# A change to a kernel

A Trainium2 kernel in raw Bass for eight cores. Each change is traced through the code before it is run; then its result is given, and at the end why.

## The inputs

From the reference program:

~~~python
D_MODEL = 1024
BATCH = 1
SEQ = 1024
DEPTH = 2
DEC_BATCH = 8
DEC_SEQ = 4
PAST_LEN = 2048
PAGE_SIZE = 128
D_MIX = D_MODEL
D_A = D_MIX // 2
HEAD_A = 64
N_HEADS_A = D_A // HEAD_A
LORA_W = 64
LORA_A = 64
LORA_G = 128
D_A_PROJ = 3 * D_A + LORA_W + LORA_A + LORA_G
SPLITS_A = (D_A, 2 * D_A, 3 * D_A, 3 * D_A + LORA_W, 3 * D_A + LORA_W + LORA_A)
D_B = D_MIX - D_A
S5_GROUP = 16
N_GROUPS_B = D_B // S5_GROUP
S5_STATE = 64
D_IN_AB = D_A_PROJ + D_B
HEAD_C = 128
HALF_C = HEAD_C // 2
N_HEADS_C = D_MIX // HEAD_C
SCALE_C = HALF_C ** -0.5
Q_BLOCK = 128
D_FF = 4 * D_MODEL
RMS_EPS = 1e-6
GN_EPS = 64e-5
DECAY_SCALE = math.exp(-0.5)
LAMBDA_INIT = 0.8 - 0.6 * math.exp(-0.3 * 1)
NEG_INF = -1e30
F32 = jnp.float32
kernel_name = 'hybrid_rwkv7_s5_diffattn_decoder_step'
~~~

The reference program's inputs, by name, type and shape, before any split over the cores:

~~~text
x_prompt: float32 [1, 1024, 1024]
x_sample: float32 [8, 4, 1024]
state_shift: float32 [8, 1792]
state_wkv: float32 [8, 8, 64, 64]
state_ssm_re: float32 [8, 32, 64]
state_ssm_im: float32 [8, 32, 64]
cache_k: float32 [160, 128, 8, 128]
cache_v: float32 [160, 128, 8, 128]
page_table: int32 [8, 16]
c_prompt: float32 [1, 1024]
c_sample: float32 [8, 1024]
norm_mix: float32 [2, 1024]
norm_mlp: float32 [2, 1024]
norm_f: float32 [1024]
w_ada: float32 [2, 1024, 6144]
b_ada: float32 [2, 6144]
w_out: float32 [2, 1024, 1024]
w_up: float32 [2, 1024, 4096]
w_down: float32 [2, 4096, 1024]
w_in_ab: float32 [1024, 2304]
rwkv_mu: float32 [1792]
rwkv_w0: float32 [512]
rwkv_w_up: float32 [64, 512]
rwkv_a0: float32 [512]
rwkv_a_up: float32 [64, 512]
rwkv_g_up: float32 [128, 512]
rwkv_k_k: float32 [512]
rwkv_k_a: float32 [512]
rwkv_r_k: float32 [8, 64]
rwkv_lnx_w: float32 [512]
rwkv_lnx_b: float32 [512]
s5_lam_re: float32 [32, 64]
s5_lam_im: float32 [32, 64]
s5_log_dt: float32 [32]
s5_b_re: float32 [32, 64, 16]
s5_b_im: float32 [32, 64, 16]
s5_c_re: float32 [32, 16, 64]
s5_c_im: float32 [32, 16, 64]
s5_d: float32 [32, 16]
s5_w_glu: float32 [512, 512]
s5_b_glu: float32 [512]
diff_w_qkv: float32 [1024, 3072]
diff_lq1: float32 [64]
diff_lk1: float32 [64]
diff_lq2: float32 [64]
diff_lk2: float32 [64]
diff_subln: float32 [128]
~~~

## The kernel

This version passes the check below. Parts that the changes do not touch are left out, as marked.

~~~python
import math
from contextlib import ExitStack
import numpy as np
import concourse.bass as bass
from concourse import mybir
F32 = mybir.dt.float32
I32 = mybir.dt.int32
F32R = mybir.dt.float32r
ALU = mybir.AluOpType
ACT = mybir.ActivationFunctionType
AX = mybir.AxisListType
P = 128
D = 1024
KT = D // P
CORES = 8
TP, NB, TS = 1024, 1, 4
NS = NB * TS
T = TP + NS
ND = NB + 1
# ... lines 20 to 29 left out
N_G, G_CH = 32, 16
# ... lines 31 to 34 left out
UW = P + 2 * NB
# ... lines 36 to 46 left out
for _name, _rows in (("norm_mix", 16), ("norm_mlp", 16), ("norm_f", 8), ("rwkv_mu", 14), ("rwkv_w0", 4),
                     ("rwkv_a0", 4), ("rwkv_k_k", 4), ("rwkv_k_a", 4), ("rwkv_r_k", 4), ("rwkv_lnx_w", 4),
                     ("rwkv_lnx_b", 4), ("s5_b_glu", 4), ("diff_subln", 1)):
    VEC[_name] = (sum(n for _, n in VEC.values()), _rows)
N_VEC = sum(n for _, n in VEC.values())
SH_M, SC_M, G_M, SH_F, SC_F, G_F = range(0, 48, 8)
N_ADA, ADA_FIRST = 48, 8
ADA_PAIR, ADA_S5_FIRST, ADA_S5_LAST = 6, 5, 3
ADA_S5 = range(N_ADA - ADA_S5_FIRST - ADA_S5_LAST, N_ADA)
AT_IN = ADA_FIRST
AT_U0 = AT_IN + 1 + 2 * N_PAIR + ADA_S5[0] - ADA_FIRST
AT_U = (AT_U0, AT_U0 + 3)
AT_ADA_S5 = [AT_U0 + 1, AT_U0 + 2] + [AT_U0 + 4 + i for i in range(len(ADA_S5) - 2)]
# ... lines 60 to 68 left out
def ada_batch(j):
    first = ADA_FIRST + j * ADA_PAIR
    return range(first, first + ADA_PAIR if j < N_PAIR - 1 else ADA_S5[0])
# ... lines 72 to 80 left out
def at_ada(n):
    if n in ADA_S5:
        return AT_ADA_S5[n - ADA_S5[0]]
    return n if n < ADA_FIRST else AT["ada", n]
# ... lines 85 to 95 left out
    before = [i for i in range(n) if slot_of(i) == slot_of(n)]
    last = before[-1] if before else None
    if n >= SPLIT_END and last < AT_OUT[0]:
        last = SPLIT_END - 1
    return last
def weight_stream(w):
# ... lines 102 to 118 left out
    u, late = dense(w_in, 0, 1792, 2), [ada[n] for n in ADA_S5]
# ... lines 120 to 125 left out
KIND = {step: kind for kind, steps in {
    "start": "step masks gain keep consts cond_sig silu vecs_turned cond_turned condT lam_dots lam_exps xin_turned xin_copied "
             "mod_sums mod_copied mod_turned mod_biased",
# ... lines 129 to 142 left out
    "s5": "scanned paired perm_made shift_turned shout_ready u_done u_copied s5_turned crow_turned crow_copied ut_turned ut_copied toeplitz by_used etx_turned rotated tm_made us_turned us_saved ut_zero "
          "etx_copied ety_turned ety_copied left h_states y_done gelu_done y_turned y_copied s5_states_turned "
          "sfin_rows d_rows dt_exp angles s5_funcs powers input_powers glu_sig glu_used",
# ... lines 146 to 151 left out
class Ledger:
# ... lines 153 to 159 left out
    def sig(self, engine, *steps, by=1):
        name = f"{engine}_{KIND.get(steps[0][0], steps[0][0])}"
# ... lines 162 to 165 left out
    def when(self, *step):
        if self.known is None:
            return self.sem("first_build"), 1
        name, value = self.known[step]
        return self.sem(name), value
    def own(self, engine, step):
        name = f"{engine}_{KIND.get(step[0], step[0])}"
# ... lines 173 to 191 left out
S5_ROWS = ("LOGDT", "LI", "DT", "AR", "AI", "MAG8", "FR", "FI", "C1", "S1", "A4R", "A4I", "P8C", "P8S", "LR", "DC",
           "TH", "W1", "W2", "W3", "W4")
U64, UI64, U16, NUI64, L16, L32, L64 = range(7)
U4, UI4, U4B, NUI4, L4 = range(5)
U_HALF = L8 + 1
U_UNITS = 2 * U_HALF
# ... lines 198 to 204 stand in the diff
N_HALF, HALF_SLOTS, PREP_LEAD, N_PREP = N_PAIR * TP // HW, 4 * TILE_LAG, 12, 10
POST = dict(zip((7, 8, 9, 10, 11, 19, 20, 21, 22, 23),
                ("mean", "center", "square", "var", "spread", "log", "exp", "norm", "gate", "out")))
POST_LAST = dict(enumerate(POST.values(), 7))
S_TM, S_D2, S_D4, S_D8, S_F, S_L1, S_L2, S_M1, S_M2, S_XY, S_ZQ, S_C0, S_C1 = range(N_STAGE)
N16 = N_PAIR * TS
# ... lines 211 to 230 left out
        first, last = (period * j if j else -PREP_LEAD), period * (j + 1) - 2 * ADA_PAIR - 1
# ... lines 232 to 246 left out
    bank, before, last, u = {}, {}, {6: None, 7: None}, 0
# ... lines 248 to 257 left out
def unit_free(unit):
    if unit is None:
        return ("mod_biased", ADA_FIRST - 1)
    return ("mod_biased", unit[1]) if unit[0] == "ada" else ("z_copied" if unit[0] == "z" else "lwa_made", unit[1], unit[2])
# ... lines 262 to 269 left out
class Memory:
    def __init__(self, nc, ctx):
# ... lines 272 to 292 left out
        self.ident, self.mean1, self.bd1 = (sb(n, [P, P]) for n in ("ident", "mean1", "bd1"))
# ... lines 294 to 302 left out
        self.shiftT = sb("shiftT", [P, ZT, NB])
# ... lines 304 to 308 left out
        self.core = sb("core_sb", [P, 1 + CORES])
# ... lines 310 to 314 left out
        self.banks = ctx.enter_context(nc.psum_tensor("banks", [P, 8, 512], F32))
# ... lines 316 to 319 left out
        self.srows = h[0:NB, 2048:2048 + ZT * P]
# ... lines 321 to 335 left out
        self.S, self.S1 = r.take(C64), r.take(C64)
# ... lines 337 to 344 left out
        self.Am, self.RN, self.SQo, self.RV = (r.take(HW) for _ in range(4))
# ... lines 346 to 355 left out
        self.few_lc, self.few_e2, self.few_sq, self.few_rk, self.few_rn, self.few_kn, self.few_bon, self.few_qo, self.few_rv = (
            r.take(N16) for _ in range(9))
# ... lines 358 to 363 left out
        self.few_kr, self.few_ka, self.few_kb = (r.take(2, N16) for _ in range(3))
# ... lines 365 to 376 left out
        self.few_s, self.few_s1, self.few_tt = (r.take(N_PAIR, C64) for _ in range(3))
# ... lines 378 to 380 left out
        self.U = r.take(N_G, L8, G_CH)
        r = Region(work, WORK)
        self.UsA = r.take(N_G, TS, G_CH, parts=NB)
        self.Us4 = r.take(N_G * G_CH, parts=NS)
        self.PWR, self.PWI = r.take(N_G, L8), r.take(N_G, L8)
        self.RPR, self.RPI = r.take(N_G, L8 - 1), r.take(N_G, L8 - 1)
        self.EC, self.ES = r.take(N_G, 17), r.take(N_G, 17)
        self.FC, self.FS = r.take(N_G, 8), r.take(N_G, 8)
# ... lines 389 to 391 left out
        self.BX, self.BY, self.CX, self.CY = (r.take(N_G, G_CH) for _ in range(4))
        r.at = BIG
        self.s5rows = r.take(3, P)
        self.c = {name: r.take(N_G) for name in S5_ROWS}
        assert lora_at <= BIG and BIG + 3 * P + N_G <= lora_at + T
        self.h0 = r.take(2, NB, N_G)
        self.h4, self.hfin = r.take(NB, N_G), r.take(N_G)
        self.rows2 = r.take(4, P)
        self.Hs = r.take(8, NC8 + 1)
        self.us = r.take(2, N_G)
# ... lines 402 to 413 left out
        self.UT = [r.take(8, UW), work[:, 8 * P:8 * P + 8 * UW].rearrange("p (g c) -> p g c", g=8)]
        self.q1, self.carry = r.take(8, G_CH), r.take(8, P)
        self.ETx, self.Tm = r.take(8, P), r.take(8, P)
        self.Yq = work[:, 0:8 * P].rearrange("p (j c) -> p j c", j=8)
        self.Yqs = r.take(4, P, parts=NB)
        r = Region(self.mbuf[:, 4 * T:8 * T], 4 * T)
        self.ETy, self.G1, self.q3 = (r.take(8, P) for _ in range(3))
# ... lines 421 to 452 left out
        self.g_m, self.g_f, self.gn, self.sf = (r.take(KT, TO) for _ in range(4))
# ... lines 454 to 483 left out
        led = Ledger(nc, ctx, known)
# ... lines 485 to 492 left out
def sync_program(nc, block, led, m, a, o):
    sig, when = led.sig, led.when
    @block.sync
    def _(sp):
        stream = weight_stream(a)
        def weights(first, last):
            for n in range(first, last):
# ... lines 500 to 505 left out
                for src, c0, cols in stream[n]:
                    kt = src.shape[0] // P
                    dst = m.slot(n)[:, at:at + kt * cols].rearrange("p (k c) -> p k c", k=kt)
                    sp.dma_start(dst, src[:, c0:c0 + cols].rearrange("(k p) c -> p k c", p=P)) \
                      .then_inc(*sig(f"slot{slot_of(n)}", ("weights_in", n), by=16))
# ... lines 511 to 525 left out
def gpsimd_program(nc, block, led, m, a, o):
    sig, when = led.sig, led.when
    @block.gpsimd
    def _(pool):
# ... lines 530 to 538 left out
        do(nc.gpsimd.memset(m.ident[:, :], 0.0))
        sel(m.ident[:, :], ALU.not_equal, 0, [[-1, P]], 1, fill=1.0)
# ... lines 541 to 574 left out
        dma(m.c["LOGDT"], a["s5_log_dt"].rearrange("(o g) -> o g", o=1).to_broadcast([P, N_G]), ("s5_rows_in",))
# ... lines 576 to 602 left out
        for v, (x, y) in enumerate((("re", "im"), ("im", "re"))):
            k = 8 + v
            pool.wait_ge(*when("crow_turned", k - 4))
            for h, src in enumerate((x, y)):
                pool.dma_start(m.rows2[0:N_G, k % 4, 64 * h:64 * h + 64], a[f"state_ssm_{src}"][0]) \
# ... lines 608 to 611 left out
        for i, who in enumerate(("s", "p")):
            pool.wait_ge(*when("sfin_rows", i))
            for h, n in enumerate(("re", "im")):
                dma(o[f"{who}_ssm_{n}"][0], m.s5rows[0:N_G, i, 64 * h:64 * h + 64], ("s5_out",))
# ... lines 616 to 655 left out
def tensor_program(nc, block, led, m):
    sig, when = led.sig, led.when
    banks = m.banks
    @block.tensor
    def _(pe):
        def mm(out, lhsT, rhs, start=True, stop=True):
            return nc.tensor.matmul(out, lhsT, rhs, start=start, stop=stop)
        def tr(out, in_):
            k = in_.shape[0]
            return nc.tensor.transpose(out, in_, m.ident[0:k, 0:k])
# ... lines 666 to 719 left out
        def dense_tiles(n0, items, src, ready=None):
            for n in range(n0, n0 + items):
                pe.wait_ge(*when("weights_in", n))
# ... lines 723 to 728 left out
        tr(banks[:, 0, 0:N_VEC], m.vrows[0:N_VEC, :])
        tr(banks[:, 0, 128:224], m.brows)
        for k in range(ZT):
            last = tr(banks[:, 2, k * NB:k * NB + NB], m.srows[:, k * P:k * P + P])
        last.then_inc(*sig("pe", ("vecs_turned",)))
        pe.wait_ge(*when("silu"))
        for k in range(KT):
            last = tr(banks[:, 1, k * ND:k * ND + ND], m.crows[:, k * P:k * P + P])
        last.then_inc(*sig("pe", ("cond_turned",)))
        for i, (t0, n) in enumerate(TILES):
            pe.wait_ge(*when("xin", i))
            for half in range(2):
                if i:
                    pe.wait_ge(*when("xin_copied", i - 1, half))
                for q in range(4):
                    k = half * 4 + q
                    last = tr(banks[:, 6 + half, q * P:q * P + n], m.yrow[0:n, i % 8, k * P:k * P + P])
                last.then_inc(*sig("pe", ("xin_turned", i, half)))
        def strip_sums(n, bank):
            for k in range(KT):
                s = slice(32 * (k % 4), 32 * (k % 4) + 32)
                ins = mm(banks[s, bank, 0:256], m.condT[:, k, :], m.wblock(at_ada(n))[:, k, :], k < 4, k >= 4)
            ins.then_inc(*sig("pe", ("mod_sums", n), ("weights_used", at_ada(n))))
        def strip_turn(n, bank):
            pe.wait_ge(*when("mod_copied", n))
            for h in range(2):
                last = mm(banks[:, bank, 256 + h * 16:256 + h * 16 + ND], m.modrow[:, h * P:h * P + P], m.pick[:, :])
            last.then_inc(*sig("pe", ("mod_turned", n)))
        def modulation(first, last):
            for n in range(first, last + 1):
                if n == first and n:
                    pe.wait_ge(*when("mod_biased", n - 1))
                elif n >= first + 2:
                    pe.wait_ge(*when("mod_biased" if n >= first + 3 else "mod_copied", n - 3 if n >= first + 3 else n - 2))
                if n < last:
                    pe.wait_ge(*when("weights_in", at_ada(n)))
                    strip_sums(n, 6 + n % 2)
                if n > first:
                    strip_turn(n - 1, 6 + n % 2)
# ... lines 768 to 781 left out
        def fill(steps):
            for kind, x, n, k in steps:
                unit = fill_unit(kind, x, n)
                bank = BANK[unit]
                if kind == "turn":
                    strip_turn(x, bank)
                elif kind == "ada":
                    pe.wait_ge(*when("weights_in", at_ada(x)))
                    pe.wait_ge(*when(*unit_free(BEFORE[unit])))
                    strip_sums(x, bank)
# ... lines 792 to 795 left out
                else:
                    zi, (t0, t1) = n // 3, CHUNKS[n % 3]
                    item = AT["v" if zi == 2 else "rk", x]
                    if k == 0:
                        pe.wait_ge(*when("weights_in", item))
# ... lines 801 to 805 left out
        def ada(batch):
            for n in batch:
                pe.wait_ge(*when("weights_in", at_ada(n)))
                pe.wait_ge(*when("mod_biased", n - 2 if n > batch[0] else n - 1))
                strip_sums(n, 6 + n % 2)
                if n > batch[0]:
                    strip_turn(n - 1, 6 + (n - 1) % 2)
            strip_turn(batch[-1], 6 + batch[-1] % 2)
# ... lines 814 to 818 left out
        def z_tile(n):
            item, at = ((AT_IN, n * P), (AT["rk", 0], (n - 2) * 1024), (AT["v", 0], 0))[(n >= 2) + (n == 4)]
            w = m.wblock(item)[:, :, at:at + P] if n < 2 else m.wblock(item, P, at)
            if n in (0, 2, 4):
                pe.wait_ge(*when("weights_in", item))
# ... lines 824 to 831 left out
        def u_unit(i):
            half, q = U_ORDER[i]
            n = AT_U[half]
            if i % U_HALF == 0:
                pe.wait_ge(*when("weights_in", n))
# ... lines 837 to 845 left out
        for s, old, new, prep, post, step in slots():
            for tile in (old, new):
                if tile:
                    tensor_rwkv_stage(pe, led, m, mm, tr, *tile)
            tensor_rwkv_around(pe, led, m, mm, prep, post)
            if step is not None:
                tensor_few(pe, led, m, mm, tr, step)
# ... lines 853 to 856 left out
        pe.wait_ge(*when("mod_biased", ada_batch(N_PAIR - 1)[-1]))
        for r in range(3):
            last = tr(banks[:, 6, r * 32:r * 32 + 32], m.s5rows[0:32, r, :])
        last.then_inc(*sig("pe", ("s5_turned",)))
        pe.wait_ge(*when("few_out_copied"))
        for j in range(N_PAIR):
            last = tr(banks[0:C64, 7, j * P:j * P + P], m.SF[:, j, :])
        last.then_inc(*sig("pe", ("states_turned",)))
        for i in range(len(U_IN_POST), U_UNITS):
            u_unit(i)
            if i == U_SHIFT:
# ... lines 868 to 870 left out
                for k in range(ZT):
                    last = tr(banks[0:ND, 4 + k // 4, (k % 4) * P:(k % 4) * P + P], m.lastz[:, k, :])
                last.then_inc(*sig("pe", ("shift_turned",)))
            if U_CROW <= i < U_CROW + 10:
                k = i - U_CROW
                pe.wait_ge(*when("crow_in", k))
                pe.wait_ge(*(when("crow_copied", k - 2) if k >= 2 else when("shout_ready")))
                n_rows = P if k < 8 else N_G
                tr(banks[:, 4 + k % 2, 0:n_rows], m.rows2[0:n_rows, k % 4, :]).then_inc(*sig("pe", ("crow_turned", k)))
            if i - 1 in U_ADA:
                n = ADA_S5[U_ADA.index(i - 1)]
                strip_turn(n, 6 + n % 2)
            if i in U_ADA:
                n = ADA_S5[U_ADA.index(i)]
                pe.wait_ge(*when("weights_in", at_ada(n)))
                pe.wait_ge(*(when("mod_biased", n - 2) if n - 2 in ADA_S5 else when("shout_ready")))
# ... lines 887 to 899 stand in the diff
        for part in range(3):
            pe.wait_ge(*when("y_copied", 3, part))
        pe.wait_ge(*when("weights_in", AT_GLU))
        for ft in range(4):
# ... lines 904 to 915 stand in the diff
        def up(g):
            hid = [x[:, 2 * (g % 2):2 * (g % 2) + 2, :] for x in (m.mhi, m.mlo)]
            split_item(up_item(g), 2, KT, m.hhi, m.hlo, norm_steps(0, 1) if g == 0 else None)
            return hid
        def down(g):
            i = 2 * (g % 2)
# ... lines 922 to 951 left out
        def own_items(n0, items, src, ready):
            for n in range(n0, n0 + items):
                i = n_own[0]
                n_own[0] += 1
                pe.wait_ge(*when("weights_in", n))
# ... lines 957 to 974 left out
        for h in range(KT):
            tr(banks[:, 4 + h // 4, (h % 4) * P:(h % 4) * P + P], m.kown[:, h, 0:OWN])
        for h in range(KT):
            last = tr(banks[0:NS, 6 + h // 4, (h % 4) * P:(h % 4) * P + P], m.kown[:, h, OWN:TO])
# ... lines 979 to 981 left out
        for s in range(H_C + 2):
# ... lines 983 to 991 left out
            for c in range(2):
# ... lines 993 to 995 left out
                if c == 0:
# ... lines 997 to 999 left out
                    for kb in range(8):
                        last = tr(banks[:, 4 + kb // 4, (kb % 4) * P:(kb % 4) * P + P],
# ... lines 1002 to 1010 left out
        tensor_sample_attention(pe, led, m, mm, tr)
# ... lines 1012 to 1023 left out
        for h in range(KT):
            tr(banks[:, h // 4, (h % 4) * P:(h % 4) * P + P], m.ho[:, h, 0:OWN])
        for h in range(KT):
            last = tr(banks[0:NS, 2 + h // 4, (h % 4) * P:(h % 4) * P + P], m.ho[:, h, OWN:TO])
        last.then_inc(*sig("pe", ("y_turned_rows",)))
def tensor_rwkv_stage(pe, led, m, mm, tr, g, stage):
    sig, when = led.sig, led.when
    j, _, cols = place(g)
    banks, p = m.banks, g % 2
# ... lines 1033 to 1036 left out
    us = (2 * p, 2 * p + 1)
    HALF = (slice(0, C64), slice(C64, P))
    units = [(h, ch) for h in range(2) for ch in range(2)]
    def cell(bank, ch, i, n=1):
# ... lines 1041 to 1053 left out
    elif stage == S_D2:
# ... lines 1055 to 1061 left out
        for i, src in enumerate((KA[:, 0, own], KA[:, 1, own], m.Z[:, j % 2, 2, cols], KR0[:, own])):
            last = tr(banks[:, a, i * P:i * P + P], src)
        last.then_inc(*sig("pe", ("tm_turned", g)))
    elif stage == S_D4:
# ... lines 1066 to 1068 left out
        for h, u in enumerate(us):
# ... lines 1070 to 1076 left out
    elif stage == S_D8:
        pe.wait_ge(*when("d4_copied", g))
        pe.wait_ge(*when("d4_copied_t", g))
        for h, u in enumerate(us):
# ... lines 1081 to 1085 left out
    elif stage == S_F:
# ... lines 1087 to 1089 left out
        for h, u in enumerate(us):
# ... lines 1091 to 1095 left out
    elif stage in (S_L1, S_M1):
# ... lines 1097 to 1100 left out
        for h, u in enumerate(us):
# ... lines 1102 to 1106 left out
    elif stage in (S_L2, S_M2):
# ... lines 1108 to 1110 left out
        for h, u in enumerate(us):
# ... lines 1112 to 1114 left out
    elif stage == S_XY:
        pe.wait_ge(*when("f_level", g, 2))
        pe.wait_ge(*when("rhs_ready", g))
        for h, u in enumerate(us):
# ... lines 1119 to 1141 left out
        bank, k = (a, b)[ch], g % N_TILE
# ... lines 1143 to 1153 left out
def tensor_rwkv_around(pe, led, m, mm, prep, post):
    sig, when = led.sig, led.when
# ... lines 1156 to 1158 left out
    if post:
        h, name = post
        j, _, cols = half_place(h)
# ... lines 1162 to 1182 left out
def tensor_few(pe, led, m, mm, tr, step):
    sig, when = led.sig, led.when
    bank = m.banks[:, 7, :]
# ... lines 1186 to 1189 left out
    if step == 1:
# ... lines 1191 to 1195 left out
        for j in range(N_PAIR):
            last = tr(bank[:, 64 + j * C64:64 + j * C64 + C64], m.SOUT[:, 1, j * P:j * P + P])
        last.then_inc(*sig("pe", ("few_sums",)))
    elif step == 5:
        pe.wait_ge(*when("few_ready"))
        for i, src in enumerate((m.few_kb[:, 0, :], m.few_kb[:, 1, :], None, m.few_kr[:, 0, :])):
            last = tr(rows[:, i * P:i * P + P], m.few_v if src is None else src)
# ... lines 1203 to 1251 left out
        mm(bank[:, 0:N16], m.bd1[:, :], m.few_sq)
        for j in range(N_PAIR):
            last = mm(bank[:, N16 + j * TS:N16 + j * TS + TS], m.lorw[:, 1, j * P:j * P + P], m.sgd[:, TP:T])
        last.then_inc(*sig("pe", ("few_var",)))
    elif step == 24:
        pe.wait_ge(*when("few_mixed"))
# ... lines 1258 to 1264 stand in the diff
        return [(gg, 8 * q + gg, (gg % 2) * 256) for gg in range(8)]
    def turn_inputs(q):
        pe.wait_ge(*(when("rotated", q - 1) if q else when("u_copied", U_UNITS - 1)))
        for gg, g, c0 in groups(q):
# ... lines 1269 to 1278 stand in the diff
                    j, rows = 2 * pair + odd, slice(32 * pair, 32 * pair + 32)
                    last = mm(banks[rows, 4 + gg // 4, (gg % 4) * P:(gg % 4) * P + P],
                              m.BBp[:, gg, 1 - odd:3 - odd, :].rearrange("p j n -> p (j n)"),
                              m.CAp[:, gg, 7 - j:15 - j, :].rearrange("p j n -> p (j n)"), not odd, bool(odd))
        last.then_inc(*sig("pe", ("toeplitz", q)))
# ... lines 1284 to 1289 stand in the diff
    def turn_y(q):
        pe.wait_ge(*when("etx_copied", q))
        if q == 0:
            pe.wait_ge(*when("perm_made"))
        for gg in range(8):
            last = mm(banks[:, 6 + gg // 4, (gg % 4) * P:(gg % 4) * P + P],
# ... lines 1296 to 1301 stand in the diff
                last = mm(banks[:, 6 + half, (gg % 4) * P:(gg % 4) * P + P], m.perm, m.G1[:, gg, :])
            last.then_inc(*sig("pe", ("paired", q, half)))
    def left(q):
        pe.wait_ge(*when("ety_copied", q))
        pe.wait_ge(*when("ut_copied", q))
        pe.wait_ge(*when("tm_made", q))
        if q:
            pe.wait_ge(*when("y_copied", q - 1, 2))
        for gg, g, c0 in groups(q):
# ... lines 1311 to 1328 stand in the diff
        for part in range(3):
            for jj in range(4):
                c0 = jj * P
                if part < 2:
                    last = tr(banks[:, part, c0:c0 + P], m.Yq[:, 4 * part + jj, :])
                else:
# ... lines 1335 to 1351 stand in the diff
        if q < 3:
            turn_y(q + 1)
def tensor_sample_attention(pe, led, m, mm, tr):
    sig, when = led.sig, led.when
    banks = m.banks
    pe.wait_ge(*when("o_copied", H_C - 1))
    pe.wait_ge(*when("o_copied", H_C - 2))
    def turn_page(b, p):
# ... lines 1360 to 1362 left out
        for half in range(2):
            if e:
                pe.wait_ge(*when("page_copied", e - 1, half))
            for q in range(4):
                h = half * 4 + q
                last = tr(banks[:, 4 + half, q * P:q * P + P], m.page(n)[:, h * P:h * P + P])
            last.then_inc(*sig("pe", ("page_turned", e, half), *([("page_used", n)] if half else [])))
    def turn_outputs(b):
        pe.wait_ge(*when("os_copied", b))
        for i in range(2):
            last = tr(banks[:, 7, i * P:i * P + P], m.Os[:, i, :])
# ... lines 1374 to 1376 left out
    for b in range(NB):
# ... lines 1378 to 1422 left out
    turn_outputs(NB - 1)
def vector_program(nc, block, led, m):
    sig, when = led.sig, led.when
    banks, v = m.banks, nc.vector
    vec = m.vec
    @block.vector
    def _(ve):
# ... lines 1430 to 1439 left out
        def cp(out, x, *steps):
            do(v.tensor_copy(out, x), *steps)
# ... lines 1442 to 1449 left out
        ident = m.ident
# ... lines 1451 to 1455 left out
        cp(m.eye[0:C64, :], m.ident[0:C64, 0:C64])
        cp(m.eye[C64:P, :], m.ident[C64:P, C64:P])
# ... lines 1458 to 1463 left out
        cp(m.shiftT[:, :, :], banks[:, 2, 0:ZT * NB].rearrange("p (k b) -> p k b", b=NB))
        ve.wait_ge(*when("cond_turned"))
        do(v.memset(m.condT[:, :, :], 0.0))
        do(v.tensor_reduce(m.pick[:, :], ident[:, :].rearrange("p (s b) -> p b s", s=4)[:, 0:ND, :], AX.X, ALU.add))
# ... lines 1468 to 1491 left out
        ve.wait_ge(*when("mod_biased", ADA_FIRST - 1))
# ... lines 1493 to 1577 left out
        ve.wait_ge(*when("mod_biased", ADA_S5[ADA_S5_FIRST - 1]))
# ... lines 1579 to 1584 left out
        for ft in range(4):
            n, s = next_set()
            ve.wait_ge(*when("glu_sig", ft))
            tt(m.mT[:, 4 + ft, :], m.yT[:, ft, :], m.sT, ALU.mult, ("glu_used", ft), *([("mixed", 0)] if ft == 3 else []))
            split_y(4 + ft)
# ... lines 1590 to 1611 left out
        def hidden_square(g, t):
            n, _ = next_set()
# ... lines 1614 to 1645 left out
        for _ in range(8):
# ... lines 1647 to 1689 left out
        ve.wait_ge(*when("mod_biased", N_ADA - 1))
# ... lines 1691 to 1734 left out
def vector_rwkv_stage(led, m, V_, g, stage):
    ve, do, tt, ts, stt, cp = (V_[x] for x in ("ve", "do", "tt", "ts", "stt", "cp"))
    when, banks, p = led.when, m.banks, g % 2
    j, k, _ = place(g)
    a, b, c = 4, 2 * p, 2 * p + 1
    KR1, QO, h = m.Z[:, j % 2, 0, place(g)[2]], m.mT[:, j, place(g)[2]], g // 4
    us = slice(2 * p, 2 * p + 2)
    F, PW = m.FF[:, us, :], m.PW
    def cells(bank, first=0):
# ... lines 1744 to 1748 left out
    elif stage == S_D2:
        ve.wait_ge(*when("d2", g))
        cp(PW[:, 0, us, :], cells(b), ("d2_copied", g))
    elif stage == S_D4:
        ve.wait_ge(*when("d4", g))
        tt(F, F, cells(b, 2), ALU.add)
        cp(PW[:, 0, us, :], cells(b), ("d4_copied", g))
# ... lines 1756 to 1761 left out
    elif stage in (S_L1, S_M1):
        lv = int(stage == S_M1)
        ve.wait_ge(*when("level_p1", g, lv))
        cp(PW[:, 0, us, :], cells(b), ("level_copied", g, lv))
# ... lines 1766 to 1774 left out
    elif stage in (S_C0, S_C1):
        ch = stage - S_C0
        q, bank = 2 * k + ch, (a, b)[ch]
        Q, _, D = (m.QTD[:, 2 * p + ch, i, :] for i in range(3))
# ... lines 1779 to 1791 left out
    ve, do, tt, ts, stt, cp = (V_[x] for x in ("ve", "do", "tt", "ts", "stt", "cp"))
    when, around, M = led.when, m.banks[:, 5, :], ALU.mult
# ... lines 1794 to 1826 left out
def vector_rwkv_post(led, m, V_, h, name):
    ve, tt, ts, stt = (V_[x] for x in ("ve", "tt", "ts", "stt"))
    when, around = led.when, m.banks[:, 5, :]
    j, _, cols = half_place(h)
# ... lines 1831 to 1844 left out
def vector_few(led, m, V_, step):
    ve, do, tt, ts, stt, cp = (V_[x] for x in ("ve", "do", "tt", "ts", "stt", "cp"))
    when, M, A = led.when, ALU.mult, ALU.add
    bank, rows = m.banks[:, 7, :], m.banks[0:N16, 7, :]
# ... lines 1849 to 1892 left out
    elif step == 8:
# ... lines 1894 to 1898 left out
        stt(m.few_ff, m.fewG[:, :, 2, :], -1.0, mid(m.ident[0:N16, 0:N16], 2), M, A, ("few_masked",))
# ... lines 1900 to 1935 left out
def vector_s5(nc, led, m, V_):
    when = led.when
    ve, do, tt, ts, stt, cp = (V_[x] for x in ("ve", "do", "tt", "ts", "stt", "cp"))
    banks, v = m.banks, nc.vector
    A, S, M = ALU.add, ALU.subtract, ALU.mult
# ... lines 1941 to 1986 left out
    tmp8 = m.q3.rearrange("p g c -> p (g c)")[:, 0:N_G * 8].rearrange("p (g i) -> p g i", g=N_G)
# ... lines 1988 to 2006 left out
    for _ in range(3):
# ... lines 2008 to 2013 left out
    for R, I in ((m.EC, m.ES), (m.FC, m.FS)):
# ... lines 2015 to 2026 left out
    do(v.memset(m.Hs[:, :, 0:1], 0.0))
# ... lines 2028 to 2031 left out
    def input_powers(q):
        gs = slice(8 * q, 8 * q + 8)
        bx, by = over(m.BX[:, gs, :], L8 - 1), over(m.BY[:, gs, :], L8 - 1)
        pr, pi = rep(m.RPR[:, gs, :], G_CH), rep(m.RPI[:, gs, :], G_CH)
        t, lo = wide(m.q3)[:, :, 0:L8 - 1, :], slice(0, L8 - 1)
        tt(m.ABx[:, :, lo, :], bx, pr, M)
        tt(t, by, pi, M)
        tt(m.ABx[:, :, lo, :], m.ABx[:, :, lo, :], t, S)
        cp(m.ABx[:, :, 7, :], m.BX[:, gs, :], ("input_powers", q))
# ... lines 2041 to 2060 left out
    ve.wait_ge(*when("crow_copied", 1))
    output_powers(0)
    input_powers(0)
# ... lines 2064 to 2066 left out
    ve.wait_ge(*when("us_saved"))
    for UT in m.UT:
        do(v.memset(UT[64:128, :, P:P + NB], 0.0))
        do(v.memset(UT[0:64, :, P + NB:UW], 0.0), *([("ut_zero",)] if UT is m.UT[1] else []))
    for q in range(4):
        gs = slice(8 * q, 8 * q + 8)
        COS, SIN = m.turns[q]
        ve.wait_ge(*when("toeplitz", q))
        if q:
            ve.wait_ge(*when("y_done", q - 1))
        for gg in range(8):
            g = 8 * q + gg
            stt(m.Tm[:, gg, :], m.ident[:, :], DC[:, g:g + 1], banks[:, 4 + gg // 4, (gg % 4) * P:(gg % 4) * P + P], M, A,
                *([("tm_made", q)] if gg == 7 else []))
# ... lines 2081 to 2086 stand in the diff
        tt(m.G1, bx[:, :, 0:P], COS, M)
        tt(m.G1, m.G1, m.q3, A)
        t, u = m.q1[:, :, 0:NB], m.q1[:, :, NB:2 * NB]
        tt(t, m.h0[:, 0, :, gs].rearrange("p b g -> p g b"), rep(A4R[:, gs], NB), M)
        tt(t, t, bx[:, :, P + NB:UW], A, ("rotated", q))
        tt(u, m.h0[:, 1, :, gs].rearrange("p b g -> p g b"), rep(A4I[:, gs], NB), M)
        tt(m.h4[:, :, gs].rearrange("p b g -> p g b"), t, u, S)
        for gg in range(8):
            g = 8 * q + gg
            mag = MAG8[:, g:g + 1].to_broadcast([P, NC8])
            do(v.tensor_tensor_scan(m.G1[:, gg, :], mag, m.G1[:, gg, :], 0.0, M, A), *([("scanned", q, gg // 4)] if gg % 4 == 3 else []))
        tt(m.Hs[:, :, 1:129], m.G1, COS, M)
        for half in range(2):
            ve.wait_ge(*when("paired", q, half))
        partner = banks[:, 6:8, :].rearrange("p b (g c) -> p (b g) c", g=4)
# ... lines 2102 to 2111 stand in the diff
    ve, do, tt, ts, stt, cp, red = (V_[x] for x in ("ve", "do", "tt", "ts", "stt", "cp", "red"))
    banks, v, ident = m.banks, nc.vector, m.ident
    ve.wait_ge(*when("o_done", H_C - 1))
    ve.wait_ge(*when("qs_saved"))
    by_row = ident[:, :].rearrange("p (g u c q) -> p u g q c", u=4, c=2, q=4)
    for half in range(2):
        red(m.csel[:, 16 * half:16 * half + 16].rearrange("p (g q) -> p g q", q=4), by_row[:, half, :, :, :], ALU.add)
    c1 = ident[:, :].rearrange("p (a c q) -> p a c q", c=2, q=4)[:, :, 1, :]
# ... lines 2120 to 2124 left out
    red(m.sel4, ident[:, :].rearrange("p (a q) -> p q a", q=4), ALU.add)
# ... lines 2126 to 2139 left out
    def outputs(b):
        ve.wait_ge(*when("os_turned", b))
        src = banks[:, 7, 0:256].rearrange("p (h s) -> p h s", s=32)
        cp(m.oo[:, :, OWN:TO], src[:, :, 0:4], ("os_done", b), *([("oT_done",)] if b == NB - 1 else []))
    qpad(0)
    for b in range(NB):
# ... lines 2146 to 2151 left out
        for p in range(N_PAGES):
# ... lines 2153 to 2159 left out
            if b and p == 2:
                outputs(b - 1)
# ... lines 2162 to 2173 left out
        if b + 2 < NB:
# ... lines 2175 to 2177 left out
    outputs(NB - 1)
def scalar_program(nc, block, led, m, a):
    sig, when = led.sig, led.when
    banks, vec = m.banks, m.vec
    @block.scalar
    def _(ac):
# ... lines 2184 to 2190 left out
        def cp(out, x, *steps):
            do(nc.scalar.copy(out, x), *steps)
# ... lines 2193 to 2222 left out
        def bias_rows(n, bank):
            layer, s = n // 24, (n % 24) * 2
            for h in range(2):
                act(m.modT[:, layer, s + h, :], banks[:, bank, 256 + h * 16:256 + h * 16 + ND], ACT.Identity,
                    *([("mod_biased", n)] if h else []), bias=m.bT[:, layer * 48 + s + h:layer * 48 + s + h + 1])
# ... lines 2228 to 2281 left out
        def fill(steps):
            for kind, x, n, k in steps:
# ... lines 2284 to 2293 left out
                elif kind == "ada":
                    mod_row(x, x == ADA_FIRST, BANK["ada", x])
                elif kind == "turn":
                    mod_bias(x, BANK["ada", x])
        def mod_row(n, first, bank):
            ac.wait_ge(*when("mod_sums", n))
            if not first:
                ac.wait_ge(*when("mod_turned", n - 1))
            cp(m.modrow, banks[:, bank, 0:256], ("mod_copied", n))
        def mod_bias(n, bank):
            ac.wait_ge(*when("mod_turned", n))
            bias_rows(n, bank)
        def ada(batch):
            for n in list(batch) + [batch[-1] + 1]:
                if n in batch:
                    mod_row(n, n == batch[0], 6 + n % 2)
                if n > batch[0]:
                    mod_bias(n - 1, 6 + (n - 1) % 2)
# ... lines 2312 to 2369 left out
        def crow(k):
# ... lines 2371 to 2375 left out
            else:
                dst, sign = m.h0[:, k % 2, 0, :], (1.0, -1.0)[k % 2]
                src = src[:, 0:N_G]
            cp(dst[0:64], src[0:64])
            act(dst[64:128], src[64:128], ACT.Copy, ("crow_copied", k), scale=sign)
        for i in range(len(U_COPY_IN_POST), U_UNITS):
# ... lines 2382 to 2388 left out
            if i == U_SHIFT:
                shift_rows()
            if U_CROW <= i < U_CROW + 10:
                crow(i - U_CROW)
            if i - 1 in U_ADA:
                n = ADA_S5[U_ADA.index(i - 1)]
                mod_bias(n, 6 + n % 2)
            if i in U_ADA:
                n = ADA_S5[U_ADA.index(i)]
# ... lines 2398 to 2405 stand in the diff
                ac.wait_ge(*when("y_done", q - 2))
            UT, gs = m.UT[q % 2], slice(8 * q, 8 * q + 8)
            for i in range(4):
                cp(UT[:, 2 * i:2 * i + 2, 0:P], banks[:, i, :].rearrange("p (g c) -> p g c", g=2)[:, :, 0:P])
            if q == 0:
                ac.wait_ge(*when("ut_zero"))
            cp(UT[0:64, :, P], m.us[0:64, 0, gs])
            cp(UT[64:128, :, P + NB], m.us[64:128, 1, gs], ("ut_copied", q))
        def turned_matrix(q, step, dst, copied):
            ac.wait_ge(*when(step, q))
            for half in range(2):
# ... lines 2417 to 2427 stand in the diff
                g0 = 64 * i
                src = banks[:, i, :].rearrange("p (g j n) -> p g j n", g=4, n=G_CH)
                dst = m.Yq[:, :, g0:g0 + 64].rearrange("p j (g n) -> p g j n", n=G_CH)
                act(dst, src, ACT.Gelu_apprx_tanh)
                src = banks[0:NB, 2 + i, :].rearrange("p (g j n) -> p g j n", g=4, n=G_CH)[:, :, 0:4, :]
                dst = m.Yqs[:, :, g0:g0 + 64].rearrange("p j (g n) -> p g j n", n=G_CH)
                act(dst, src, ACT.Gelu_apprx_tanh, *([("gelu_done", q)] if i else []))
            if q < 3:
                turned_matrix(q + 1, *matrix_x)
            ac.wait_ge(*when("y_turned", q))
            for part in range(3):
# ... lines 2439 to 2441 left out
                else:
                    dst, src = smp(m.yT[:, q, :]).rearrange("p b j -> p j b"), src[:, :, 0:NB]
                cp(dst, src, ("y_copied", q, part))
            if q < 3:
                turned_matrix(q + 1, *matrix_y)
        ac.wait_ge(*when("s5_states_turned"))
        cp(m.s5rows[0:N_G, 0, :], banks[0:N_G, 6, 0:P], ("sfin_rows", 0))
        cp(m.s5rows[0:N_G, 1, :], banks[0:N_G, 6, P:2 * P], ("sfin_rows", 1))
        def split_y(k):
            cp(m.hhi[:, k, :], m.mT[:, k, :], ("y_hi", k))
        def split_weights(n):
            if n >= SPLIT_END:
                return
            ac.wait_ge(*when("weights_in", n))
# ... lines 2456 to 2464 left out
        split_weights(AT_OUT[0])
        for ft in range(4):
            n, s = next_set()
            ac.wait_ge(*when("set_done", n))
            if ft:
                ac.wait_ge(*when("glu_used", ft - 1))
# ... lines 2471 to 2480 stand in the diff
        def split_norm(layer, w):
            for k in range(KT):
                ac.wait_ge(*when("h_scaled", layer, w, k))
                u, G, sh = m.sq[:, k % 2, :], m.gain[:, layer, w, k, :], m.modT[:, layer, (SH_M, SH_F)[w] + k, :]
                for i, cols in enumerate((slice(0, TP), slice(TP, T))):
                    act(u[:, cols], u[:, cols], ACT.Identity, bias=sh[:, i:i + 1], scale=G[:, i:i + 1])
                cp(m.hhi[:, k, :], u, ("h_hi", layer, w, k))
        ac.wait_ge(*when("s5_out"))
        for _ in range(8):
# ... lines 2490 to 2504 left out
        def down(g):
            for _ in range(KT):
# ... lines 2507 to 2586 left out
def scalar_rwkv_stage(ac, led, m, act, cp, g, stage):
    when, banks, p = led.when, m.banks, g % 2
    a, b, c = 4, 2 * p, 2 * p + 1
    us = slice(2 * p, 2 * p + 2)
    def cells(bank):
        return banks[:, bank, 0:P].rearrange("p (u t) -> p u t", t=C64)
    if stage == S_D2:
        ac.wait_ge(*when("d2", g))
        cp(m.PW[:, 1, us, :], cells(c), ("d2_copied_t", g))
        ac.wait_ge(*when("tm_turned", g))
        cp(m.TM[:, p, :, :], banks[:, a, :].rearrange("p (i f) -> p i f", i=4), ("tm_ready", g))
    elif stage == S_D4:
        ac.wait_ge(*when("d4", g))
        cp(m.PW[:, 1, us, :], cells(c), ("d4_copied_t", g))
    elif stage == S_D8:
        ac.wait_ge(*when("d8", g))
        cp(m.PW[:, 0, us, :], cells(c), ("d8_copied", g))
# ... lines 2604 to 2607 left out
    elif stage in (S_L1, S_M1):
        lv = int(stage == S_M1)
        ac.wait_ge(*when("level_p1", g, lv))
        cp(m.FT[:, us, :], cells(a), ("level_copied_t", g, lv))
# ... lines 2612 to 2620 left out
    when = led.when
# ... lines 2622 to 2637 left out
def scalar_rwkv_post(ac, led, m, act, h, name):
    when = led.when
    j, _, cols = half_place(h)
# ... lines 2641 to 2649 left out
    when, bank = led.when, m.banks[:, 7, :]
# ... lines 2651 to 2663 left out
def scalar_sample_attention(nc, ac, led, m, act, cp):
    when = led.when
    banks = m.banks
    for b in range(NB):
# ... lines 2668 to 2680 left out
_OUTS = [("y_prompt", (1, OWN, D)), ("y_sample", (NB, TS, D)), ("p_shift", (1, 1792)), ("p_wkv", (1, 8, 64, 64)),
         ("p_ssm_re", (1, 32, 64)), ("p_ssm_im", (1, 32, 64)), ("p_k", (1, OWN, H_C, P)), ("p_v", (1, OWN, H_C, P)),
         ("s_shift", (NB, 1792)), ("s_wkv", (NB, 8, 64, 64)), ("s_ssm_re", (NB, 32, 64)), ("s_ssm_im", (NB, 32, 64)),
         ("s_k", (NB, TS, H_C, P)), ("s_v", (NB, TS, H_C, P))]
_BY_ROWS = ("y_prompt", "p_k", "p_v")
_BY_SAMPLE = ("x_sample", "state_shift", "state_wkv", "state_ssm_re", "state_ssm_im", "page_table", "c_sample")
def kernel(**inputs):
# ... lines 2688 to 2700 left out
    _, known = build(None)
    nc, _ = build(known)
# ... lines 2703 to 2709 left out
    return tuple(joined(n) for n, _ in _OUTS)
~~~

## The check

Each version is built for the chip and then run in the instruction-level simulator with its race detector on. The run must end, and the outputs must be finite and agree with the reference within bounds. A version can fail by a data race, a semaphore race, a deadlock, NaN or inf, wrong values, a read of memory that it has not written, or a refusal by the build. The simulator fills memory that was never written with NaN and refuses most reads of bytes that still belong to an earlier tile.

## Change 1, to the kernel above

~~~diff
--- before.py
+++ after.py
@@ -198,7 +198,7 @@
 U_ORDER = [(half, q) for half in range(2) for q in (L8, *range(L8))]
 U_IN_POST = {"mean": 0, "var": 1, "gate": 2}
 U_COPY_IN_POST = {"var": 0, "exp": 1}
-U_SHIFT, U_CROW, U_ADA, U_US = 4, 6, (5, 7, 12, 14, 16), 15
+U_SHIFT, U_CROW, U_ADA, U_US = 4, 6, (5, 7, 11, 13, 15), 16
 N_TILE, N_STAGE, TILE_LAG = TP // P, 13, 7
 N_ALL = N_PAIR * N_TILE
 HW = 4 * P
@@ -887,13 +887,13 @@
                 strip_sums(n, 6 + n % 2)
             if i == U_US:
                 pe.wait_ge(*when("us_in"))
-                pe.wait_ge(*when("crow_copied", 9))
+                pe.wait_ge(*when("mod_biased", ADA_S5[ADA_S5_FIRST - 2]))
                 for g in range(N_G):
                     us = m.UsA[:, g, :, :].rearrange("p j n -> p (j n)")
-                    mm(banks[0:64, 4, g:g + 1], us, m.ident[0:NB, 0:NB])
-                    last = mm(banks[64:128, 4, N_G + g:N_G + g + 1], us, m.ident[0:NB, 0:NB])
+                    mm(banks[0:64, 7, g:g + 1], us, m.ident[0:NB, 0:NB])
+                    last = mm(banks[64:128, 7, N_G + g:N_G + g + 1], us, m.ident[0:NB, 0:NB])
                 last.then_inc(*sig("pe", ("us_turned",)))
-        tensor_s5(pe, led, m, mm, tr)
+        tensor_s5(pe, led, m, mm, tr, strip_sums, strip_turn)
         pe.wait_ge(*when("s5_states"))
         tr(banks[0:N_G, 6, 0:P], m.h4[:, 0, :])
         tr(banks[0:N_G, 6, P:2 * P], m.hfin).then_inc(*sig("pe", ("s5_states_turned",)))
@@ -904,12 +904,6 @@
             w = m.slot(AT_GLU).rearrange("p (k c) -> p k c", k=4)
             ptile(lambda k: w[:, k, ft * P:ft * P + P], lambda k: m.yT[:, k, :], kts=4,
                   used=AT_GLU if ft == 3 else None)
-            if ft:
-                n = ADA_S5[ADA_S5_FIRST + ft - 1]
-                pe.wait_ge(*when("weights_in", at_ada(n)))
-                pe.wait_ge(*(when("mod_biased", n - 1) if ft > 1 else when("sfin_rows", 1)))
-                strip_sums(n, 7)
-                strip_turn(n, 7)
         for n in range(4):
             split_item(AT_OUT[0] + n, 2, KT, m.hhi, m.hlo, [("y_split", k) for k in range(KT)] if n == 0 else None)
         norm_sums((0, 1))
@@ -1258,7 +1252,7 @@
         for j in range(N_PAIR):
             last = tr(bank[0:C64, j * P:j * P + P], m.few_s1[:, j, :])
         last.then_inc(*sig("pe", ("few_out",)))
-def tensor_s5(pe, led, m, mm, tr):
+def tensor_s5(pe, led, m, mm, tr, strip_sums, strip_turn):
     sig, when = led.sig, led.when
     banks = m.banks
     def groups(q):
@@ -1269,10 +1263,11 @@
             last = tr(banks[:, gg // 2, c0:c0 + P], m.U[:, g, :, :].rearrange("p j n -> p (j n)"))
         last.then_inc(*sig("pe", ("ut_turned", q)))
     def toeplitz(q):
-        pe.wait_ge(*(when("by_used", q - 1) if q else when("us_saved")))
+        pe.wait_ge(*(when("by_used", q - 1) if q else when("crow_copied", 9)))
         pe.wait_ge(*when("powers", q))
         for gg, g, _ in groups(q):
             if q and gg == 4:
+                strip_turn(ADA_S5[ADA_S5_FIRST + q - 1], 7)
                 turn_inputs(q)
             for odd in range(2):
                 for pair in range(4):
@@ -1284,6 +1279,8 @@
     def turn_x(q):
         pe.wait_ge(*when("input_powers", q))
         pe.wait_ge(*(when("h_states", q - 1) if q else when("mod_biased", ADA_S5[ADA_S5_FIRST - 1])))
+        if q == 0:
+            pe.wait_ge(*when("us_saved"))
         for gg in range(8):
             last = tr(banks[:, 6 + gg // 4, (gg % 4) * P:(gg % 4) * P + P], m.ABx[:, gg, :, :].rearrange("p j n -> p (j n)"))
         last.then_inc(*sig("pe", ("etx_turned", q)))
@@ -1296,6 +1293,8 @@
                       m.ABx[:, gg, :, :].rearrange("p j n -> p (j n)"), m.perm)
         last.then_inc(*sig("pe", ("ety_turned", q)))
     def pair_up(q):
+        if q < 3:
+            pe.wait_ge(*when("mod_biased", ADA_S5[ADA_S5_FIRST + q]))
         for half in range(2):
             pe.wait_ge(*when("scanned", q, half))
             for gg in range(4 * half, 4 * half + 4):
@@ -1311,18 +1310,21 @@
             mm(banks[:, gg // 2, c0:c0 + UW], m.ETx[:, gg, :], m.UT[q % 2][:, gg, :])
             last = mm(banks[:, 4 + gg // 2, c0:c0 + UW], m.ETy[:, gg, :], m.UT[q % 2][:, gg, :])
         last.then_inc(*sig("pe", ("left", q)))
-    def outputs(q):
-        pe.wait_ge(*when("h_states", q))
+    def out_at(gg):
+        return banks[:, gg // 4, (gg % 4) * P:(gg % 4) * P + P]
+    def outputs_of_inputs(q):
         if q < 3:
             pe.wait_ge(*when("ut_copied", q + 1))
         for gg, g, _ in groups(q):
-            UT = m.UT[q % 2][:, gg, :]
-            out = banks[:, gg // 4, (gg % 4) * P:(gg % 4) * P + P]
-            outs = banks[0:NB, 2 + gg // 4, (gg % 4) * P:(gg % 4) * P + P]
-            mm(out, UT[:, 0:P], m.Tm[:, gg, :], True, False)
-            mm(out, m.Hs[:, gg, 0:P], m.carry[:, gg, :], False, True)
-            mm(outs, UT[:, P:P + NB], m.Tm[:, gg, :], True, False)
-            last = mm(outs, m.h0[:, 0, :, g], m.carry[:, gg, :], False, True)
+            mm(out_at(gg), m.UT[q % 2][:, gg, 0:P], m.Tm[:, gg, :], gg % 4 == 0, False)
+        for gg, g, _ in groups(q):
+            outs = banks[0:NB, 2 + gg // 4, (gg % 4) * P:(gg % 4) * P + 64]
+            mm(outs, m.UT[q % 2][:, gg, P:P + NB], m.Tm[:, gg, 0:64], True, False)
+            mm(outs, m.h0[:, 0, :, g], m.carry[:, gg, 0:64], False, True)
+    def outputs_of_states(q):
+        pe.wait_ge(*when("h_states", q))
+        for gg, g, _ in groups(q):
+            last = mm(out_at(gg), m.Hs[:, gg, 0:P], m.carry[:, gg, :], False, gg % 4 == 3)
         last.then_inc(*sig("pe", ("y_done", q)))
     def turn_outputs(q):
         pe.wait_ge(*when("gelu_done", q))
@@ -1335,17 +1337,22 @@
                     last = tr(banks[:, 2, c0:c0 + NB], m.Yqs[:, jj, :])
         last.then_inc(*sig("pe", ("y_turned", q)))
     toeplitz(0)
+    turn_x(0)
     turn_inputs(0)
-    turn_x(0)
     turn_y(0)
     for q in range(4):
         left(q)
         if q < 3:
+            n = ADA_S5[ADA_S5_FIRST + q]
+            pe.wait_ge(*when("weights_in", at_ada(n)))
+            pe.wait_ge(*when("by_used", q))
+            strip_sums(n, 7)
             toeplitz(q + 1)
         else:
-            pe.wait_ge(*when("by_used", q))
+            pe.wait_ge(*when("rotated", q))
         pair_up(q)
-        outputs(q)
+        outputs_of_inputs(q)
+        outputs_of_states(q)
         if q < 3:
             turn_x(q + 1)
         turn_outputs(q)
@@ -2081,6 +2088,8 @@
         cp(m.carry, m.CAp[:, :, 8:16, :].rearrange("p g j n -> p g (j n)"))
         if q < 3:
             output_powers(q + 1)
+            ve.wait_ge(*when("ety_turned", q))
+            input_powers(q + 1)
         ve.wait_ge(*when("left", q))
         bx, by = (banks[:, b:b + 4, :].rearrange("p b (g c) -> p (b g) c", g=2) for b in (0, 4))
         tt(m.q3, by[:, :, 0:P], SIN, M, ("by_used", q))
@@ -2102,10 +2111,7 @@
         tt(m.q3, partner, SIN, M)
         tt(m.Hs[:, :, 1:129], m.Hs[:, :, 1:129], m.q3, S)
         cp(m.hfin[:, gs], m.Hs[:, :, 128], ("h_states", q), *([("s5_states",)] if q == 3 else []))
-        if q < 3:
-            ve.wait_ge(*when("ety_turned", q))
-            input_powers(q + 1)
-        if q == 0:
+        if q == 1:
             rotations(3)
 def vector_sample_attention(nc, led, m, V_):
     when = led.when
@@ -2398,8 +2404,8 @@
                 mod_row(n, False, 6 + n % 2)
             if i == U_US:
                 ac.wait_ge(*when("us_turned"))
-                cp(m.us[0:64, 0, :], banks[0:64, 4, 0:N_G])
-                cp(m.us[64:128, 1, :], banks[64:128, 4, N_G:2 * N_G], ("us_saved",))
+                cp(m.us[0:64, 0, :], banks[0:64, 7, 0:N_G])
+                cp(m.us[64:128, 1, :], banks[64:128, 7, N_G:2 * N_G], ("us_saved",))
         def turned_inputs(q):
             ac.wait_ge(*when("ut_turned", q))
             if q >= 2:
@@ -2417,11 +2423,14 @@
                 cp(dst[:, 4 * half:4 * half + 4, :], banks[:, 6 + half, :].rearrange("p (g c) -> p g c", g=4),
                    *([(copied, q)] if half else []))
         matrix_x, matrix_y = ("etx_turned", m.ETx, "etx_copied"), ("ety_turned", m.ETy, "ety_copied")
+        turned_matrix(0, *matrix_x)
         turned_inputs(0)
-        turned_matrix(0, *matrix_x)
         turned_matrix(0, *matrix_y)
         for q in range(4):
             if q < 3:
+                n = ADA_S5[ADA_S5_FIRST + q]
+                mod_row(n, False, 7)
+                mod_bias(n, 7)
                 turned_inputs(q + 1)
             ac.wait_ge(*when("y_done", q))
             for i in range(2):
@@ -2471,10 +2480,6 @@
             for c, (t0, t1) in enumerate(CHUNKS):
                 act(m.sT[:, t0:t1], banks[:, s + c, 0:t1 - t0], ACT.Sigmoid, *([("glu_sig", ft), ("set_free", n)] if c == 2 else []),
                     bias=vec("s5_b_glu", ft))
-            if ft:
-                n = ADA_S5[ADA_S5_FIRST + ft - 1]
-                mod_row(n, False, 7)
-                mod_bias(n, 7)
             ac.wait_ge(*when("glu_used", ft))
             split_y(4 + ft)
         split_weights(AT_OUT[0] + 1)
~~~

### Trace

1. The diff, hunk by hunk.
- Constants: `U_ADA` becomes `(5, 7, 11, 13, 15)`, `U_US` becomes 16.
- PE u loop: the `us` matmuls go from bank 4 to bank 7 and wait `mod_biased` of `ADA_S5[3]`.
- PE GLU loop: strips for `ADA_S5[5..7]` and the `sfin_rows` wait leave; `tensor_s5` receives the two helpers.
- `toeplitz`: q=0 waits `crow_copied` 9; for q≥1 a `strip_turn` on bank 7 at gg=4.
- `turn_x(0)` also waits `us_saved`; `pair_up(q<3)` waits `mod_biased`.
- `outputs` splits into an input half and a state half, with one start per bank; sample outputs shrink to 64 columns.
- PE driver: `turn_x(0)` precedes `turn_inputs(0)`; `strip_sums(n, 7)` follows `by_used`; q=3 waits `rotated`.
- DVE: `input_powers(q + 1)` moves ahead of `left`; `rotations(3)` moves to q=1.
- ACT: `us` copies read bank 7; ETx copy goes first; `mod_row`/`mod_bias` enter the q loop and leave the GLU loop.

2. Units and constants. `U_UNITS` = 2·9 = 18, so i=0..17; `ADA_S5` = 40..47. Sums of 40..44 fall at i=5, 7, 11, 13, 15 and turns at 6, 8, 12, 14, 16, on banks 6, 7, 6, 7, 6. At i=11 PE waits `mod_biased` 40, which ACT posts at i=6; at i=15 it waits 42, posted at i=12. Each `mod_row` waits the previous `mod_turned`, so `modrow` is not overwritten early. The weight items are `AT_U0`+1, +2, +4, +5, +6; items +4 to +6 are used after i=9, where item `AT_U0+3` must already be in. Slot formulas are left out, but 44 came at i=16 before, also ahead of i=17, the last use of item +3.

3. `us` in bank 7. At i=16 PE first turns 44 into bank 6, then waits `mod_biased` 43, the last bank 7 reader. It waits `us_in`, writes 64 columns and posts `us_turned`. ACT at i=16 copies bank 7 after that wait and posts `us_saved`. Could bank 7 be rewritten earlier? `turn_x(0)` is the next writer and has gained `pe.wait_ge(*when("us_saved"))`. Could toeplitz(0), on banks 4 and 5, meet crow reads? Crow 9 comes at i=15 and `crow_copied` 9 is waited. Closed.

4. Opening order. PE: toeplitz(0), turn_x(0), turn_inputs(0), turn_y(0). ACT: ETx copy, UT copy, ETy copy. The ETx copy waits `etx_turned`, which needs `input_powers` 0, posted by DVE before its `us_saved` wait. `ut_zero` needs `us_saved` and DVE's earlier work. turn_y waits `etx_copied`, so banks 6 and 7 are free. No cycle. The ETx copy now precedes the `ut_zero` wait; could ETx lie over something DVE still uses in lines 2064 to 2066? Those lines are left out. No printed line shows such an overlap; the ETx copy does follow `input_powers(0)`.

5. Strips at q=0 (n=45). PE: left(0), `weights_in`, `by_used` 0, `strip_sums(45, 7)`. left wrote banks 4 to 7; the only `by` read carries `by_used`, so bank 7 is free. ACT `mod_row` waits `mod_sums` 45 and `mod_turned` 44 (i=16), and copies. PE writes toeplitz(1) gg 0..3 into bank 4, then `strip_turn(ADA_S5[5])` waits `mod_copied` 45. ACT `mod_bias` reads columns 256 on and posts `mod_biased` 45. pair_up(0), the next bank 7 writer, waits it. Indices: `toeplitz(q + 1)` uses FIRST+(q+1)-1 = FIRST+q, the same n. q=1 gives 46, q=2 gives 47; q=3 gives none on both engines.

6. Could this ring hang? ACT does mod_row, mod_bias, turned_inputs(q+1), then waits `y_done` q. PE does sums, half of toeplitz, turn, turn_inputs(q+1) (waits `rotated` q), pair_up, outputs. DVE `by_used` q needs left(q), which needs `ety_copied`, `ut_copied` and `tm_made`, all before. toeplitz(q+1) needs `powers` q+1, posted before DVE waits `left`. No cycle. Items 45 to 47 are `AT_U0`+7..+9, earlier in the stream than any slot they would block; the sync-engine waits of lines 500 to 505 are left out.

7. `input_powers(q + 1)` early. It writes `ABx` and `q3`. `ABx` readers are turn_x(q) and turn_y(q); `ety_turned` q follows both on PE, where matmuls complete in order. turn_y(q) is issued before left(q), so the wait is satisfiable. `q3` is DVE scratch rewritten by the `by` product right after. turn_x(q+1) waits `input_powers` q+1. Closed. `rotations(3)` runs after q=1, before q=3 reads `turns[3]`; its body is left out, and its state resembles the earlier place: ABx of the next q is already live in both.

8. Output banks. For q<3 the input half needs banks 0 to 3: turn_inputs(q+1) waited `rotated` q, after the last `bx` read, and `ut_copied` q+1 covers ACT. For q=3 `rotated` 3 is waited directly; its instruction is the last one reading `bx`. `carry` used to be covered by `h_states`; now `scanned` q, waited in pair_up, is posted by DVE later than the carry copy. `h0` was ready at `crow_copied` 9. `Tm` was waited in left. DVE rewrites `Tm`, `carry` and `Hs` only after `y_done` q-1, posted after both halves.

9. Accumulation. Bank 0: gg=0 starts with a 128-row output and clears the bits of the whole bank; gg=1..3 without start find clear bits and overwrite their own 128 columns. The state half then adds on all four, with bits set. The Trainium skill's PSUM page names exactly this: first_mm only on the first matmul in a bank and disjoint columns. Bank 1 repeats it at gg=4. The sample matmuls start each time, but in banks 2 and 3, and each gg pair is finished before the next start clears bits; cleared bits leave data. Nothing else writes banks 0 or 1 until turn_outputs, which waits `gelu_done`.

10. 64 columns: `Tm[:, gg, 0:64]` and `carry[:, gg, 0:64]` are j=0..3 times 16. ACT reads `[:, :, 0:4, :]`, the same 64 per group. No unwritten column is read.

11. UT reuse: turned_inputs(q+1) with q+1≥2 waits `y_done` q-1, after every UT read of that buffer. pair_up's banks 6 and 7 are read by DVE after `paired`, and turn_x(q+1) waits `h_states` q.

12. GLU tail. Without `sfin_rows`, could bank 6 be rewritten under ACT? ACT issues those copies before any GLU sigmoid, and PE's later work waits `y_split`, fed by `split_y` after them. `mod_biased` 47 is posted earlier than before, which only eases its waiters. The PE and ACT blocks left the GLU loop together, so no wait lacks its increment.

13. Forecast: a pass. The riskiest new access is the split accumulation over banks 0 and 1, closed by `gg % 4 == 0` as the only start per bank; next is bank 7, closed by `by_used` before and `mod_biased` after. Remaining risk lies in left-out memory maps and weight-load waits.

Verdict before the run: it passes the check (chance of passing: 82 in 100).

### Result

The version passed the check. It also gave the right result on a Trainium2 chip.

## Why change 1 passed

A near version failed with a data race:

~~~text
PsumBankConflict: PSUM bank conflict (core 0): PE WRITE(banks) and the earlier Activation READ(banks) both use PSUM bank 7, partitions 0-31, and nothing orders them: the earlier instruction is Activation instruction #790 and engine PE is only synchronized with Activation instructions through #789.
Prior Instruction I-23494 : ACT TensorCopy wait:S[pe_s5]>=30 out=[dt.float32@work_set+10952:[[16432, 64], [1, 32]]] in=[dt.float32@banks_set+3584:[[4096, 64], [1, 32]]]  update:S[scalar_start]++1
[cut]
~~~

From that version to this one:

~~~diff
--- before.py
+++ after.py
@@ -1268,4 +1268,5 @@
         for gg, g, _ in groups(q):
             if q and gg == 4:
+                strip_turn(ADA_S5[ADA_S5_FIRST + q - 1], 7)
                 turn_inputs(q)
             for odd in range(2):
@@ -1279,4 +1280,6 @@
         pe.wait_ge(*when("input_powers", q))
         pe.wait_ge(*(when("h_states", q - 1) if q else when("mod_biased", ADA_S5[ADA_S5_FIRST - 1])))
+        if q == 0:
+            pe.wait_ge(*when("us_saved"))
         for gg in range(8):
             last = tr(banks[:, 6 + gg // 4, (gg % 4) * P:(gg % 4) * P + P], m.ABx[:, gg, :, :].rearrange("p j n -> p (j n)"))
@@ -1343,6 +1346,6 @@
             n = ADA_S5[ADA_S5_FIRST + q]
             pe.wait_ge(*when("weights_in", at_ada(n)))
+            pe.wait_ge(*when("by_used", q))
             strip_sums(n, 7)
-            strip_turn(n, 7)
             toeplitz(q + 1)
         else:
~~~

The easiest place to break is PSUM bank 7 once the `us` columns move there. At i = 16 PE turns them into `banks[0:64, 7, g:g + 1]` and ACT copies them out with `cp(m.us[0:64, 0, :], banks[0:64, 7, 0:N_G])`. The next printed bank 7 writer is `turn_x(0)`, for gg = 4 to 7. Its old wait on ACT is `mod_biased` 44, and ACT posts that just before the `us` copies. The new `pe.wait_ge(*when("us_saved"))` covers the second copy, and with it the first, ACT being strict FIFO.

The near version lacks that wait. Its message names ACT #790, a read of 64 partitions by 32 columns at 3584 = 7 · 512 in `banks`, which is the first `us` copy; PE is ordered only through #789, which fits the `mod_biased` 44 instruction. The PE instruction is cut, but only a `turn_x(0)` transpose fits. What PE runs between the `us` matmuls and `turn_x(0)` is the same in both versions, and `turn_y(0)` waits `etx_copied`, which ACT posts after the `us` copies, so the other two differing hunks touch only bank 7 writes already ordered after this read.

In the original kernel the columns lay in bank 4, where `toeplitz(0)` waited `us_saved`. The rule is in the message and on the Trainium skill's PSUM page: two engines on one bank and quadrant must be ordered. The near version on a chip: not run. This version gave the right result on one.

The trace in hindsight. The forecast was right. Step 3 decided it: it named `turn_x(0)` as the next bank 7 writer and quoted the `us_saved` wait whose absence the near version's message shows. Several rested on left-out lines: weight slots (2, 6), the lines before DVE's `us_saved` wait (4), where `powers` is posted (6), the body of `rotations` (7), and in 12 the GLU banks and where `y_split` is posted. The pass in the simulator settles that the ring of step 6 ends and that its race detector found no unordered pair on banks 6 and 7. The chip result adds that the single start per bank of step 9 gave right sums there.

To carry over. When a change moves a short-lived result to another PSUM bank, find that bank's next writer and check that it waits for the copy out itself, not for a signal the reading engine posts one instruction earlier.
